# A change to a kernel

A Trainium2 kernel in Tile. Each change is traced through the code before it is run; then its result is given, and at the end why.

## The inputs

From the reference program:

~~~python
D_MODEL = 1024
BATCH = 1
SEQ = 512
DEPTH = 1
N_MEM = 256
RMS_EPS = 1e-6
GN_EPS = 1e-5
ATT_HEADS = 8
ATT_HEAD_DIM = 64
ATT_WIDTH = ATT_HEADS * ATT_HEAD_DIM
ROT_DIM = ATT_HEAD_DIM // 4
ROPE_THETA = 500000.0
DILATED_PATTERNS = ((128, 1), (512, 4), (2048, 16))
RET_HEADS = 4
RET_HEAD_DIM = 128
RET_WIDTH = RET_HEADS * RET_HEAD_DIM
RET_CHUNK = 128
RET_ROPE_THETA = 10000.0
MIX_WIDTH = ATT_WIDTH + RET_WIDTH
IN_PROJ_WIDTH = 3 * ATT_WIDTH + 4 * RET_WIDTH
XATT_HEADS = 4
XATT_HEAD_DIM = D_MODEL // XATT_HEADS
FFN_HIDDEN = -(-(8 * D_MODEL) // (3 * 256)) * 256
kernel_name = "hymba_dilated_retention_hybrid_layer"
_drawn_inputs = setup_inputs
def setup_inputs(seed: int = 0) -> dict:
    key = jax.random.key(seed)
    ks = jax.random.split(key, 20)
    def w(k, shape, fan_in):
        return jax.random.normal(k, shape, jnp.float32) * (fan_in ** -0.5)
    def gain(k, n):
        return 1.0 + 0.05 * jax.random.normal(k, (DEPTH, n), jnp.float32)
    return {
        "x": jax.random.normal(ks[0], (BATCH, SEQ, D_MODEL), jnp.float32),
        "mem": jax.random.normal(ks[1], (BATCH, N_MEM, D_MODEL), jnp.float32),
        "pre_mix_g": gain(ks[2], D_MODEL),
        "post_mix_g": gain(ks[3], D_MODEL),
        "w_in": w(ks[4], (DEPTH, D_MODEL, IN_PROJ_WIDTH), D_MODEL),
        "attn_gn_g": gain(ks[5], ATT_WIDTH),
        "ret_gn_g": gain(ks[6], RET_WIDTH),
        "w_out": w(ks[7], (DEPTH, MIX_WIDTH, D_MODEL), MIX_WIDTH),
        "pre_mem_g": gain(ks[8], D_MODEL),
        "post_mem_g": gain(ks[9], D_MODEL),
        "mem_norm_g": gain(ks[10], D_MODEL),
        "w_q_mem": w(ks[11], (DEPTH, D_MODEL, D_MODEL), D_MODEL),
        "w_kv_mem": w(ks[12], (DEPTH, D_MODEL, 2 * D_MODEL), D_MODEL),
        "w_o_mem": w(ks[13], (DEPTH, D_MODEL, D_MODEL), D_MODEL),
        "pre_ffn_g": gain(ks[14], D_MODEL),
        "post_ffn_g": gain(ks[15], D_MODEL),
        "w_gate_up": w(ks[16], (DEPTH, D_MODEL, 2 * FFN_HIDDEN), D_MODEL),
        "w_down": w(ks[17], (DEPTH, FFN_HIDDEN, D_MODEL), FFN_HIDDEN),
    }
def setup_inputs(seed=0):
    import zlib
    import numpy as np
    out = dict(_drawn_inputs(seed))
    spreads = {}
    factors = {'ret_gn_g': 2.731}
    for name, (base, spread) in spreads.items():
        noise = np.random.default_rng([zlib.crc32(name.encode()), seed]).standard_normal(out[name].shape)
        drawn = base * np.exp(spread * noise) if base else spread * noise
        out[name] = __import__('jax').numpy.asarray(drawn.astype(out[name].dtype))
    for name, factor in factors.items():
        out[name] = (out[name] * factor).astype(out[name].dtype)
    return out
~~~

## The kernel

This version passes the check below.

~~~python
import math
from contextlib import ExitStack
import numpy as np
import concourse.bass as bass
import concourse.tile as tile
from concourse import mybir
from concourse.masks import make_identity
from concourse._compat import with_exitstack
F32 = mybir.dt.float32
F32R = mybir.dt.float32r
BF16 = mybir.dt.bfloat16
I32 = mybir.dt.int32
AF = mybir.ActivationFunctionType
ALU = mybir.AluOpType
AX = mybir.AxisListType
P = 128
D = 1024
S = 512
NM = 256
KT = D // P
TB = S // P
AH, AD = 8, 64
RH, RD = 4, 128
ROT = 16
XH, XD = 4, 256
FF = 2816
FT = FF // P
EPS = 1e-6
GN_EPS = 1e-5
PATTERNS = ((128, 1), (512, 4), (2048, 16))
NEG = -1.0e30
@with_exitstack
def hybrid_layer(ctx, tc, t, out):
    nc = tc.nc
    cp = ctx.enter_context(tc.tile_pool(name="cp", bufs=1))
    up = ctx.enter_context(tc.tile_pool(name="up", bufs=20))
    rawp = ctx.enter_context(tc.tile_pool(name="rawp", bufs=2))
    wk = ctx.enter_context(tc.tile_pool(name="wk", bufs=4))
    sm = ctx.enter_context(tc.tile_pool(name="sm", bufs=4))
    psp = ctx.enter_context(tc.tile_pool(name="psp", bufs=8, space=bass.MemoryType.PSUM))
    cnt = [0]
    def uname(p):
        cnt[0] += 1
        return f"{p}{cnt[0]}"
    def bank(name):
        return psp.tile([P, 512], F32, tag="ps", name=uname(name))
    def unit(name, dt=F32):
        return up.tile([P, 2048], dt, tag="u", name=uname(name))
    def pair(name):
        return unit(name + "h", F32R), unit(name + "l", F32R)
    def work(name):
        return wk.tile([P, 512], F32, tag="w2k", name=uname(name))
    def row(name):
        return wk.tile([P, D], F32, tag="w4k", name=uname(name), bufs=2)
    def junk():
        return wk.tile([P, D], BF16, tag="junk", name=uname("junk"), bufs=1)
    def small(shape, name):
        big = math.prod(shape[1:]) > 8
        return sm.tile(shape, F32, tag="big" if big else "tiny", name=uname(name), bufs=2 if big else 40)
    def cut(pr, *idx):
        return pr[0][idx], pr[1][idx]
    def part(pr, c0, n):
        return pr[0][:, c0:c0 + n], pr[1][:, c0:c0 + n]
    def mm3(o, sta, mov, start, stop):
        (sh, sl), (mh, ml) = sta, mov
        nc.tensor.matmul(o, lhsT=sh, rhs=mh, start=start, stop=False)
        nc.tensor.matmul(o, lhsT=sh, rhs=ml, start=False, stop=False)
        nc.tensor.matmul(o, lhsT=sl, rhs=mh, start=False, stop=stop)
    def split(src, hi, lo, scale=None):
        if scale is None:
            nc.scalar.copy(hi, src)
            nc.vector.tensor_sub(lo, src, hi.bitcast(F32))
        else:
            nc.scalar.mul(hi, src, scale)
            nc.vector.scalar_tensor_tensor(lo, src, scale, hi.bitcast(F32), op0=ALU.mult, op1=ALU.subtract)
    def load(src, dst=None, cuts=1):
        raw = rawp.tile([P, 2048], F32, tag="raw", name=uname("raw"))
        w = pair("w")
        n = 2048 // cuts
        for i in range(cuts):
            c = slice(i * n, (i + 1) * n)
            nc.sync.dma_start(raw[:, c], src[:, c])
            split(raw[:, c], w[0][:, c], w[1][:, c])
        return w
    def rsqrt(v, n, name):
        y = small([P, n], name + "y")
        w = small([P, n], name + "w")
        nc.vector.tensor_scalar(y.bitcast(I32), v.bitcast(I32), -0.5, 1597463007.0, op0=ALU.mult, op1=ALU.add)
        for _ in range(3):
            nc.vector.tensor_mul(w, y, y)
            nc.vector.scalar_tensor_tensor(w, w, -0.5, v, op0=ALU.mult, op1=ALU.mult)
            nc.vector.scalar_tensor_tensor(y, w, 1.5, y, op0=ALU.add, op1=ALU.mult)
        return y
    def row_rstd(rows, n, width, name, eps=EPS):
        ss = small([P, n], name + "s")
        for i, r in enumerate(rows):
            nc.scalar.activation(junk()[:, :width], r, AF.Square, accum_out=ss[:, i:i + 1])
        v = small([P, n], name + "v")
        nc.vector.tensor_scalar(v, ss, 1.0 / width, eps, op0=ALU.mult, op1=ALU.add)
        return rsqrt(v, n, name)
    def load_rows(name):
        x = [unit("x") for _ in range(2)]
        for i in range(2):
            nc.sync.dma_start(x[i].rearrange("p (b d) -> p b d", b=2),
                              t["x"][i * 256:(i + 1) * 256, :].rearrange("(b p) d -> p b d", p=P))
        return [x[b // 2][:, (b % 2) * D:(b % 2 + 1) * D] for b in range(TB)]
    def load_gain(name):
        g = wk.tile([P, D], F32, tag="g", name=uname("g"), bufs=2)
        src = t[name]
        nc.sync.dma_start(g, bass.AP(tensor=src.tensor, offset=src.offset, ap=[[0, P], [1, D]]))
        return g
    def bcast_row(col, n, name):
        dst = work(name)
        ps = bank("bc")
        for b in range(n):
            dg = wk.tile([P, P], F32, tag="diag", name=uname("diag"), bufs=2)
            nc.vector.tensor_scalar_mul(dg, ident, col[:, b:b + 1])
            nc.tensor.matmul(ps[:, b * P:(b + 1) * P], lhsT=ones, rhs=dg, start=True, stop=True)
        nc.vector.tensor_copy(dst[:, :n * P], ps[:, :n * P])
        return dst[:, :n * P]
    gT = cp.tile([P, 3, KT], F32, name="gT")
    nc.sync.dma_start(gT, t["gT"])
    hT = [pair("hT") for _ in range(2)]
    def hx(k, c0, n):
        return part(hT[k // 4], (k % 4) * S + c0, n)
    def load_xT(k):
        raw = work("xraw")
        nc.sync.dma_start(raw, t["xT"][:, k, :])
        split(raw, *hx(k, 0, S), gT[:, 0, k:k + 1])
    w_rqk = []
    load_xT(0)
    ident = cp.tile([P, P], F32, name="ident")
    ones = cp.tile([P, P], F32, name="ones")
    w_rqk.append(load(t["w_in"][0], cuts=4))
    load_xT(1)
    nc.gpsimd.memset(ones, 1.0)
    make_identity(nc, ident)
    load_xT(2)
    load_xT(3)
    w_rqk.append(load(t["w_in"][1], cuts=2))
    for k in range(4, KT):
        load_xT(k)
    w_rqk.append(load(t["w_in"][2]))
    x = load_rows("x")
    w_rqk.append(load(t["w_in"][3]))
    rope = unit("rope").rearrange("p (c s) -> p c s", c=4)
    nc.sync.dma_start(rope, t["rope"])
    rqT, rkT = unit("rqT"), unit("rkT")
    pss = [bank("rqk") for _ in range(8)]
    def rqk(f, k):
        w = w_rqk[k // 2]
        mm3(pss[f], part(w, (k % 2) * D + f * P, P), hx(k, 0, S), k == 0, k == KT - 1)
    for k in range(4):
        for f in range(8):
            rqk(f, k)
    rstd0 = row_rstd(x, TB, D, "r0")
    rbc = None
    for f in range(8):
        for k in range(4, KT):
            rqk(f, k)
        ps = pss[f]
        if rbc is None:
            sc = work("sc")
            nc.scalar.copy(sc, ps)
            ps = sc
            pss[0] = None
            rbc = bcast_row(rstd0, TB, "rbc")
            for i in range(4):
                nc.gpsimd.tensor_mul(rope[:, i, :], rope[:, i, :], rbc)
        dst = (rqT if f % 2 == 0 else rkT)[:, (f // 2) * S:(f // 2 + 1) * S]
        t1, t2 = work("t1"), work("t2")
        nc.vector.tensor_mul(t1, ps, rope[:, 0, :])
        nc.vector.tensor_mul(t2[0:64], ps[64:128], rope[64:128, 1, :])
        nc.vector.tensor_mul(t2[64:128], ps[0:64], rope[0:64, 1, :])
        nc.gpsimd.tensor_add(dst, t1, t2)
    def tok_proj(c0, name, evict):
        ws = [load(t["w_in"][c0 + i]) for i in range(2)]
        def one(b):
            ps = bank(name)
            for k in range(KT):
                mm3(ps, hx(k, b * P, P), part(ws[k // 4], (k % 4) * 512, 512), k == 0, k == KT - 1)
            evict(b, ps)
        return [lambda b=b: one(b) for b in range(TB)]
    rv, rg = unit("rv"), unit("rg")
    def evict_rv(b, ps):
        nc.scalar.mul(rv[:, b * 512:(b + 1) * 512], ps, rstd0[:, b:b + 1])
    def evict_rg(b, ps):
        nc.scalar.activation(rg[:, b * 512:(b + 1) * 512], ps, AF.Silu, scale=rstd0[:, b:b + 1])
    for f in tok_proj(4, "rv", evict_rv):
        f()
    decay = unit("decay").rearrange("p (h s) -> p h s", h=RH)
    nc.sync.dma_start(decay, t["decay"])
    lmask = cp.tile([P, S], F32, name="lmask")
    nc.sync.dma_start(lmask, t["lmask"])
    for f in tok_proj(6, "rg", evict_rg):
        f()
    yT = [pair("yT") for _ in range(2)]
    def yx(k, c0, n):
        return part(yT[k // 4], (k % 4) * S + c0, n)
    def y_transposed(src, k):
        ps = bank("yt")
        for b in range(TB):
            nc.tensor.transpose(ps[:, b * P:(b + 1) * P], src[:, b * P:(b + 1) * P], ident)
        split(ps, *yx(k, 0, S), gT[:, 2, k:k + 1])
    off = [0, 512, 1024, 896]
    inn, ret = {}, {}
    def ret_inner(h):
        u = unit("innT")
        inn[h] = []
        for m in range(TB):
            n = S - m * P
            ps = bank("inn")
            nc.tensor.matmul(ps[:, :n], lhsT=rkT[:, h * S + m * P:h * S + (m + 1) * P],
                             rhs=rqT[:, h * S + m * P:(h + 1) * S], start=True, stop=True)
            it = u[:, off[m]:off[m] + n]
            nc.vector.tensor_mul(it, ps[:, :n], decay[:, h, :n])
            inn[h].append(it)
    def ret_outer(h):
        ro = bank("ro")
        st = small([P, TB, 6], "rst")
        mv = small([P, TB, 2], "rmv")
        for b in range(TB):
            for m in range(b + 1):
                nc.tensor.matmul(ro[:, b * P:(b + 1) * P], lhsT=inn[h][m][:, (b - m) * P:(b - m + 1) * P],
                                 rhs=rv[:, m * 512 + h * RD:m * 512 + (h + 1) * RD],
                                 start=m == 0, stop=m == b)
        del inn[h]
        for b in range(TB):
            nc.vector.bn_stats(st[:, b, :], ro[:, b * P:(b + 1) * P])
        for b in range(TB):
            nc.vector.bn_aggr(mv[:, b, :], st[:, b, :])
        v = small([P, TB], "rvv")
        nc.vector.tensor_scalar(v, mv[:, :, 1], GN_EPS, None, op0=ALU.add)
        rs = rsqrt(v, TB, "rr")
        z = work("rz")
        for b in range(TB):
            nc.vector.tensor_scalar(z[:, b * P:(b + 1) * P], ro[:, b * P:(b + 1) * P], mv[:, b, 0:1], rs[:, b:b + 1],
                                    op0=ALU.subtract, op1=ALU.mult)
        rgh = rg.rearrange("p (b h d) -> p b h d", b=TB, h=RH)[:, :, h, :]
        y = work("ry")
        nc.gpsimd.tensor_mul(y.rearrange("p (b d) -> p b d", b=TB), z.rearrange("p (b d) -> p b d", b=TB), rgh)
        ret[h] = y
    def ret_out(h):
        y_transposed(ret.pop(h), 4 + h)
    aqT, akT = unit("aqT"), unit("akT")
    av = unit("av")
    def head_proj(c0, dst, name):
        ws = {}
        def one(f):
            if f % 2 == 0:
                ws[f // 2] = load(t["w_in"][c0 + f // 2])
            w = ws[f // 2]
            ps = bank(name)
            for k in range(KT):
                mm3(ps, part(w, k * 256 + (f % 2) * P, P), hx(k, 0, S), k == 0, k == KT - 1)
            t1, t2 = work("t1"), work("t2")
            nc.vector.tensor_mul(t1, ps, rope[:, 2, :])
            for q in range(4):
                a, b = slice(q * 32, q * 32 + 32), slice((q ^ 1) * 32, (q ^ 1) * 32 + 32)
                nc.vector.tensor_mul(t2[a], ps[b], rope[b, 3, :])
            nc.gpsimd.tensor_add(dst[:, f * S:(f + 1) * S], t1, t2)
        return [lambda f=f: one(f) for f in range(4)]
    def evict_av(b, ps):
        nc.scalar.mul(av[:, b * 512:(b + 1) * 512], ps, rstd0[:, b:b + 1])
    scale = AD ** -0.5
    poff = [512 + 384, 1024, 512, 0]
    pts, pTs, oTb, lsum, ypair = {}, {}, {}, {}, {}
    def att_scores(h):
        pr, hh = h // 2, h % 2
        rows = slice(hh * 64, hh * 64 + 64)
        if hh == 0:
            lsum[pr] = small([P, TB, 2], "al")
        l = lsum[pr]
        pt = unit("p")
        mx = small([P, TB], "amx")
        nm = small([P, TB], "anm")
        bk = [bank("s") for _ in range(3)]
        for qb in (3, 2, 0, 1):
            n = (qb + 1) * P
            ps = bk[poff[qb] // 512][:, poff[qb] % 512:poff[qb] % 512 + n]
            nc.tensor.matmul(ps, lhsT=aqT[rows, pr * S + qb * P:pr * S + (qb + 1) * P],
                             rhs=akT[rows, pr * S:pr * S + n], start=True, stop=True)
            nc.vector.tensor_tensor_reduce(pt[:, poff[qb]:poff[qb] + n], ps, lmask[:, S - n:S], scale,
                                           -3.0e38, ALU.add, ALU.max, mx[:, qb:qb + 1])
        nc.vector.tensor_scalar_mul(nm, mx, -1.0)
        for qb in (3, 2, 0, 1):
            c = slice(poff[qb], poff[qb] + (qb + 1) * P)
            nc.scalar.activation(pt[:, c], pt[:, c], AF.Exp, bias=nm[:, qb:qb + 1], scale=1.0,
                                 accum_out=l[:, qb, hh:hh + 1])
        pts[h] = pt
    def att_transposes(h):
        pt = pts.pop(h)
        u = unit("pT")
        bk = [bank("ptr") for _ in range(3)]
        for kb in (0, 1, 3, 2):
            ps = bk[off[kb] // 512]
            for qb in range(kb, TB):
                o = off[kb] % 512 + (qb - kb) * P
                nc.tensor.transpose(ps[:, o:o + P], pt[:, poff[qb] + kb * P:poff[qb] + (kb + 1) * P], ident)
        nc.scalar.copy(u[:, 0:512], bk[0])
        nc.vector.tensor_copy(u[:, 512:1024], bk[1])
        nc.scalar.copy(u[:, 1024:1280], bk[2][:, :256])
        pTs[h] = u
    def att_values(h):
        pr, hh = h // 2, h % 2
        rows = slice(hh * 64, hh * 64 + 64)
        if hh == 0:
            oTb[pr] = bank("oT")
        u = pTs.pop(h)
        for kb in range(TB):
            nc.tensor.matmul(oTb[pr][rows, kb * P:S], lhsT=av[:, kb * 512 + h * AD:kb * 512 + (h + 1) * AD],
                             rhs=u[:, off[kb]:off[kb] + S - kb * P], start=kb == 0, stop=kb == TB - 1)
        if hh == 1:
            ot = work("ot")
            nc.scalar.copy(ot, oTb.pop(pr))
            oTb[pr] = ot
    def att_norm(pr):
        ot = oTb.pop(pr)
        l = lsum.pop(pr)
        ps = bank("otr")
        for b in range(TB):
            nc.tensor.transpose(ps[:, b * P:(b + 1) * P], ot[:, b * P:(b + 1) * P], ident)
        sq = work("sq")
        nc.scalar.activation(sq, ps, AF.Square)
        ss = small([P, TB, 2], "ass")
        nc.vector.tensor_reduce(ss, sq.rearrange("p (b h d) -> p b h d", b=TB, h=2), axis=AX.X, op=ALU.add)
        l2 = small([P, TB, 2], "al2")
        nc.vector.tensor_mul(l2, l, l)
        nc.vector.tensor_scalar_mul(l2, l2, EPS)
        v = small([P, TB * 2], "avv")
        nc.vector.scalar_tensor_tensor(v.rearrange("p (b h) -> p b h", b=TB), ss, 1.0 / AD, l2,
                                       op0=ALU.mult, op1=ALU.add)
        rs = rsqrt(v, TB * 2, "ar").rearrange("p (b h) -> p b h", b=TB)
        y = work("ya")
        nc.vector.tensor_tensor(y.rearrange("p (b h d) -> p b h d", b=TB, h=2),
                                ps.rearrange("p (b h d) -> p b h d", b=TB, h=2),
                                rs[:, :, :, None].to_broadcast([P, TB, 2, AD]), op=ALU.mult)
        ypair[pr] = y
    def att_out(pr):
        y_transposed(ypair.pop(pr), pr)
    mem = {}
    def mem_prepare():
        raw = rawp.tile([P, KT, NM], F32, tag="raw", name=uname("memTr"))
        nc.sync.dma_start(raw, t["memT"])
        m = pair("memT")
        for k in range(KT):
            split(raw[:, k, :], *part(m, k * NM, NM), gT[:, 1, k:k + 1])
        mem["T"] = m
        mrow = rawp.tile([P, 2, D], F32, tag="raw", name=uname("mrow"))
        nc.sync.dma_start(mrow, t["mem"].rearrange("(b p) d -> p b d", p=P))
        mem["r"] = row_rstd([mrow[:, b, :] for b in range(2)], 2, D, "rm")
        mem["bc"] = bcast_row(mem["r"], 2, "mbc")
        mem["k"], mem["v"] = pair("kT"), pair("vm")
    def mem_keys(f):
        if f % 2 == 0:
            mem["w"] = load(t["w_kv"][f // 2])
        ps = bank("mk")
        for k in range(KT):
            mm3(ps[:, :NM], part(mem["w"], k * 256 + (f % 2) * P, P), part(mem["T"], k * NM, NM), k == 0, k == KT - 1)
        kf = work("kf")
        nc.vector.tensor_mul(kf[:, :NM], ps[:, :NM], mem["bc"])
        hi, lo = part(mem["k"], f * NM, NM)
        nc.scalar.copy(hi, kf[:, :NM])
        nc.gpsimd.tensor_sub(lo, kf[:, :NM], hi.bitcast(F32))
    def mem_values(c, b):
        if b == 0:
            mem["w"] = [load(t["w_kv"][4 + 2 * c + i]) for i in range(2)]
        ps = bank("mv")
        for k in range(KT):
            mm3(ps, part(mem["T"], k * NM + b * P, P), part(mem["w"][k // 4], (k % 4) * 512, 512), k == 0, k == KT - 1)
        vf = work("vf")
        nc.scalar.mul(vf, ps, mem["r"][:, b:b + 1])
        hi, lo = part(mem["v"], b * D + c * 512, 512)
        nc.scalar.copy(hi, vf)
        nc.gpsimd.tensor_sub(lo, vf, hi.bitcast(F32))
    def weave(main, fill, every):
        main, fill = list(main), list(fill)
        done = 0
        for i, m in enumerate(main):
            m()
            while fill and done < (i + 1) * every:
                fill.pop(0)()
                done += 1
        return fill
    def steps(n, stages):
        r = []
        for i in range(n + len(stages) - 1):
            for s, fn in enumerate(stages):
                if 0 <= i - s < n:
                    r.append(lambda fn=fn, j=i - s: fn(j))
        return r
    aq = head_proj(8, aqT, "aq")
    ak = head_proj(10, akT, "ak")
    rest = weave(steps(RH, [ret_inner, ret_outer, ret_out]), aq + ak, 0.5)
    avs = tok_proj(12, "av", evict_av)
    for f in rest:
        f()
    att_scores(0)
    avs[0]()
    avs[1]()
    att_scores(1)
    avs[2]()
    att_transposes(0)
    avs[3]()
    mem_prepare()
    main = []
    for i in range(AH):
        if i + 2 < AH:
            main.append(lambda h=i + 2: att_scores(h))
        if i + 1 < AH:
            main.append(lambda h=i + 1: att_transposes(h))
        main.append(lambda h=i: att_values(h))
        if i % 2 == 0 and i >= 2:
            main.append(lambda p=i // 2 - 1: att_norm(p))
        if i % 2 == 1 and i >= 3:
            main.append(lambda p=i // 2 - 1: att_out(p))
    fill = [lambda f=f: mem_keys(f) for f in range(8)] + [lambda c=c, b=b: mem_values(c, b) for c in range(2) for b in range(2)]
    rest = weave(main, fill, 0.3)
    x = load_rows("x")
    g1 = load_gain("post_mix_g")
    rest.pop(0)()
    att_norm(3)
    w_out = {2: load(t["w_out"][2])}
    for f in rest:
        f()
    att_out(3)
    for c in (3, 0, 1):
        w_out[c] = load(t["w_out"][c])
    def residual(pss, b, g):
        ss = small([P, 2], "ps")
        z = row("z")
        for n in range(2):
            c = slice(n * 512, (n + 1) * 512)
            nc.scalar.activation(junk()[:, :512], pss[n], AF.Square, accum_out=ss[:, n:n + 1])
            nc.vector.tensor_mul(z[:, c], pss[n], g[:, c])
        v = small([P, 1], "pv")
        nc.vector.tensor_add(v, ss[:, 0:1], ss[:, 1:2])
        nc.vector.tensor_scalar(v, v, 1.0 / D, EPS, op0=ALU.mult, op1=ALU.add)
        rs = rsqrt(v, 1, "pr")
        for n in range(2):
            c = slice(n * 512, (n + 1) * 512)
            nc.vector.scalar_tensor_tensor(x[b][:, c], z[:, c], rs, x[b][:, c], op0=ALU.mult, op1=ALU.add)
    def normed(b, g):
        rs = row_rstd([x[b]], 1, D, "nr")
        h = row("h")
        nc.vector.scalar_tensor_tensor(h, x[b], rs, g, op0=ALU.mult, op1=ALU.mult)
        return h
    def transposed(src, dst, nt, c0):
        for half in range(2):
            ps = bank("tp")
            for j in range(4):
                k = half * 4 + j
                nc.tensor.transpose(ps[:, j * P:(j + 1) * P], src[:, k * P:(k + 1) * P], ident)
            d = [a.rearrange("p (k s) -> p k s", s=nt)[:, half * 4:half * 4 + 4, c0:c0 + P] for a in dst(half)]
            split(ps.rearrange("p (k s) -> p k s", k=4), *d)
    order = (4, 5, 6, 7, 0, 1, 2, 3)
    def out_proj(bs, lhs, ws, ks, name, outer):
        pss = {b: [bank(name) for _ in range(2)] for b in bs}
        def one(b, n, i):
            k = ks[i]
            mm3(pss[b][n], lhs(k, b), part(ws[k // 2], (k % 2) * D + n * 512, 512), i == 0, i == KT - 1)
        for c in range(outer):
            for b in bs:
                for n in range(2):
                    for i in (2 * c, 2 * c + 1):
                        one(b, n, i)
        for b in bs:
            for n in range(2):
                for i in range(2 * outer, KT):
                    one(b, n, i)
        return pss
    def y_lhs(k, b):
        return yx(k, b * P, P)
    g2 = load_gain("pre_mem_g")
    HT = 2
    h2 = {}
    def mix_half(hf):
        bs = (2 * hf, 2 * hf + 1)
        pss = out_proj(bs, y_lhs, w_out, order, "o1", 2)
        hs = []
        for b in bs:
            residual(pss[b], b, g1)
            hs.append(normed(b, g2))
        return hs
    def to_half(hs, hf, store):
        p = pair("hh")
        for i, h in enumerate(hs):
            transposed(h, lambda half: p, 256, i * P)
        store[hf] = p
    hs0 = mix_half(0)
    hs1 = mix_half(1)
    w_out.clear()
    wq = [load(t["w_q"][c]) for c in range(4)]
    to_half(hs0, 0, h2)
    qT, pT, oT = {}, {}, {}
    def query(hf, f):
        if f == 0:
            qT[hf] = pair("qT")
        ps = bank("q")
        for k in range(KT):
            mm3(ps[:, :256], part(wq[f // 2], k * 256 + (f % 2) * P, P), part(h2[hf], k * 256, 256), k == 0, k == KT - 1)
        split(ps[:, :256], *part(qT[hf], f * 256, 256))
    xs = XD ** -0.5
    pms = {}
    def x_scores(b):
        hf, c0 = b // 2, (b % 2) * P
        pm = row("pm")
        l = small([P, XH], "xl")
        mx = small([P, XH], "xm")
        nm = small([P, XH], "xn")
        rl = small([P, XH], "xr")
        kT = mem["k"]
        for hp in range(2):
            ps = bank("xs")
            for h in (2 * hp, 2 * hp + 1):
                for d in range(2):
                    f = 2 * h + d
                    mm3(ps[:, (h % 2) * NM:(h % 2 + 1) * NM], part(qT[hf], f * 256 + c0, P), part(kT, f * NM, NM),
                        d == 0, d == 1)
            c = slice(2 * hp, 2 * hp + 2)
            nc.vector.tensor_reduce(mx[:, c], ps.rearrange("p (h m) -> p h m", h=2), axis=AX.X, op=ALU.max)
            nc.vector.tensor_scalar_mul(nm[:, c], mx[:, c], -xs)
            for h in (2 * hp, 2 * hp + 1):
                nc.scalar.activation(pm[:, h * NM:(h + 1) * NM], ps[:, (h % 2) * NM:(h % 2 + 1) * NM], AF.Exp,
                                     bias=nm[:, h:h + 1], scale=xs, accum_out=l[:, h:h + 1])
            nc.vector.reciprocal(rl[:, c], l[:, c])
            for h in (2 * hp, 2 * hp + 1):
                m = slice(h * NM, (h + 1) * NM)
                nc.vector.tensor_scalar_mul(pm[:, m], pm[:, m], rl[:, h:h + 1])
        pms[b] = pm
    def x_transposes(b):
        hf = b // 2
        if b % 2 == 0:
            pT[hf] = pair("xpT")
        transposed(pms.pop(b), lambda half: pT[hf], 256, (b % 2) * P)
    def x_values(hf):
        oT[hf] = pair("oTx")
        v = mem["v"]
        for f in range(8):
            h = f // 2
            ps = bank("xo")
            for m in range(2):
                mm3(ps[:, :256], part(v, m * D + f * P, P), part(pT[hf], (2 * h + m) * 256, 256), m == 0, m == 1)
            split(ps[:, :256], *part(oT[hf], f * 256, 256))
        del pT[hf]
    def o_lhs(k, b):
        return part(oT[b // 2], k * 256 + (b % 2) * P, P)
    for f in range(8):
        query(0, f)
    to_half(hs1, 1, h2)
    for f in range(4):
        query(1, f)
    x_scores(0)
    query(1, 4)
    query(1, 5)
    x_scores(1)
    query(1, 6)
    query(1, 7)
    h2.clear()
    wo = [load(t["w_o"][c]) for c in range(4)]
    g3 = load_gain("post_mem_g")
    x_transposes(0)
    x_scores(2)
    x_transposes(1)
    x_scores(3)
    x_values(0)
    x_transposes(2)
    nat = tuple(range(KT))
    g4 = load_gain("pre_ffn_g")
    h3 = [pair("h3") for _ in range(2)]
    def mem_block(b):
        residual(out_proj((b,), o_lhs, wo, nat, "o2", 0)[b], b, g3)
        return normed(b, g4)
    def h3_block(h, b):
        transposed(h, lambda half: [a.rearrange("p (k s) -> p k s", k=4) for a in h3[half]], S, b * P)
    def to_h3(h, b):
        for half in range(2):
            ps = bank("tp")
            for j in range(4):
                k = half * 4 + j
                nc.tensor.transpose(ps[:, j * P:(j + 1) * P], h[:, k * P:(k + 1) * P], ident)
            d = [a.rearrange("p (k s) -> p k s", k=4)[:, :, b * P:(b + 1) * P] for a in h3[half]]
            split(ps.rearrange("p (k s) -> p k s", k=4), *d)
    h = mem_block(0)
    x_transposes(3)
    x_values(1)
    ha = mem_block(1)
    to_h3(h, 0)
    hb = mem_block(2)
    to_h3(ha, 1)
    hc = mem_block(3)
    af = []
    def gx(k, c0, n):
        return part(h3[k // 4], (k % 4) * S + c0, n)
    def gate_up(w, pg, pu, c0, n):
        for j, ps in enumerate((pg, pu)):
            for k in range(KT):
                mm3(ps[:, c0:c0 + n], part(w, k * 256 + j * P, P), gx(k, c0, n), k == 0, k == KT - 1)
    def swish(f, pg, pu):
        sg = work("sg")
        nc.scalar.activation(sg, pg, AF.Silu)
        if f % 4 == 0:
            af.append(unit("af"))
        nc.vector.tensor_mul(af[-1][:, (f % 4) * S:(f % 4 + 1) * S], sg, pu)
    first = []
    for f in range(2):
        w, pg, pu = load(t["w_gu"][f]), bank("g"), bank("u")
        gate_up(w, pg, pu, 0, 256)
        if f == 0:
            to_h3(hb, 2)
        first.append((w, pg, pu))
    to_h3(hc, 3)
    for f, (w, pg, pu) in enumerate(first):
        gate_up(w, pg, pu, 256, 256)
        swish(f, pg, pu)
    first.clear()
    for f in range(2, FT):
        w, pg, pu = load(t["w_gu"][f]), bank("g"), bank("u")
        gate_up(w, pg, pu, 0, S)
        swish(f, pg, pu)
    g5 = load_gain("post_ffn_g")
    aT = {}
    def split_a(i):
        hi, lo = pair("a")
        for j in range(min(4, FT - 4 * i)):
            c = slice(j * S, (j + 1) * S)
            nc.scalar.copy(hi[:, c], af[i][:, c])
            nc.gpsimd.tensor_sub(lo[:, c], af[i][:, c], hi[:, c].bitcast(F32))
        aT[i] = hi, lo
    pss = [[bank("dn") for _ in range(2)] for _ in range(TB)]
    NL = 4
    def down(b, n, k, w):
        mm3(pss[b][n], part(aT[k // 4], (k % 4) * S + b * P, P), part(w, (k % 2) * D + n * 512, 512),
            k == 0, k == FT - 1)
    for c in range(FT // 2 - NL):
        if c % 2 == 0:
            split_a(c // 2)
        w = load(t["w_dn"][c])
        for b in range(TB):
            for n in range(2):
                for k in (2 * c, 2 * c + 1):
                    down(b, n, k, w)
    for i in range(len(af)):
        if i not in aT:
            split_a(i)
    ws = [load(t["w_dn"][c]) for c in range(FT // 2 - NL, FT // 2)]
    for b in range(TB):
        for n in range(2):
            for k in range(FT - 2 * NL, FT):
                down(b, n, k, ws[(k - (FT - 2 * NL)) // 2])
        residual(pss[b], b, g5)
        for n in range(2):
            c = slice(n * 512, (n + 1) * 512)
            nc.sync.dma_start(out[b * P:(b + 1) * P, c], x[b][:, c])
def _constants():
    f = np.float32
    pos = np.arange(S).astype(f)
    def table(dim, theta):
        inv = (f(theta) ** (-(np.arange(0, dim, 2).astype(f) / f(dim)))).astype(f)
        ang = pos[:, None] * inv[None, :]
        return np.cos(ang).astype(f), np.sin(ang).astype(f)
    rope = np.zeros((P, 4, S), f)
    cos, sin = table(RD, 10000.0)
    rope[:64, 0], rope[64:, 0] = cos.T, cos.T
    rope[:64, 1], rope[64:, 1] = sin.T, -sin.T
    cos, sin = table(ROT, 500000.0)
    rope[:, 2] = 1.0
    for r in (0, 64):
        rope[r:r + 8, 2], rope[r + 32:r + 40, 2] = cos.T, cos.T
        rope[r:r + 8, 3], rope[r + 32:r + 40, 3] = sin.T, -sin.T
    log_g = np.log(f(1.0) - f(2.0) ** (f(-5.0) - np.arange(RH, dtype=f))).astype(f)
    rel = np.arange(S, dtype=f)[None, :] - np.arange(P, dtype=f)[:, None]
    decay = np.where(rel[:, None, :] >= 0, np.exp(log_g[None, :, None] * np.maximum(rel, 0)[:, None, :]), 0)
    decay = decay * RD ** -0.5
    d = np.arange(P)[:, None] + (S - P) - np.arange(S)[None, :]
    cnt = sum(((d >= 0) & (d <= w) & (d % r == 0)).astype(np.int64) for w, r in PATTERNS)
    lmask = np.where(cnt > 0, np.log(np.maximum(cnt, 1)) / AD ** -0.5, NEG)
    return {"rope": rope, "decay": np.ascontiguousarray(decay, f), "lmask": np.ascontiguousarray(lmask, f)}
def _layout(inp):
    a = {k: np.asarray(v) for k, v in inp.items()}
    def cols(w, c0):
        return w[:, c0:c0 + 256].reshape(KT, P, 256).transpose(1, 0, 2).reshape(P, 2048)
    def tiles(w, ca, cb):
        return np.concatenate([w[:, ca:ca + P].reshape(KT, P, P), w[:, cb:cb + P].reshape(KT, P, P)], axis=2) \
            .transpose(1, 0, 2).reshape(P, 2048)
    def wide(w, c0, half):
        return w[half * 512:(half + 1) * 512, c0:c0 + 512].reshape(4, P, 512).transpose(1, 0, 2).reshape(P, 2048)
    def rows(w):
        n = w.shape[0] // 256
        return w.reshape(n, 2, P, w.shape[1]).transpose(0, 2, 1, 3).reshape(n, P, 2048)
    wi = a["w_in"][0]
    rqk = np.concatenate([wi[:, c0 + h * P:c0 + (h + 1) * P] for h in range(RH) for c0 in (1536, 2048)], axis=1)
    dims = np.concatenate([np.arange(0, 8), np.arange(16, 40), np.arange(8, 16), np.arange(40, 64)])
    perm = np.concatenate([h * AD + dims for h in range(AH)])
    w_in = list(rows(rqk))
    for c0 in (2560, 3072):
        w_in += [wide(wi, c0, 0), wide(wi, c0, 1)]
    for c0 in (0, 512):
        w = wi[:, c0:c0 + 512][:, perm]
        w_in += [cols(w, 0), cols(w, 256)]
    w_in += [wide(wi, 1024, 0), wide(wi, 1024, 1)]
    kv = a["w_kv_mem"][0]
    w_kv = [cols(kv, 256 * c) for c in range(4)]
    for c0 in (1024, 1536):
        w_kv += [wide(kv, c0, 0), wide(kv, c0, 1)]
    gu = a["w_gate_up"][0]
    w_gu = [tiles(gu, f * P, FF + f * P) for f in range(FT)]
    x = a["x"][0]
    mem = a["mem"][0]
    gT = np.stack([a["pre_mix_g"][0], a["mem_norm_g"][0],
                   np.concatenate([a["attn_gn_g"][0], a["ret_gn_g"][0]])])
    return {
        "x": x, "xT": x.T.reshape(KT, P, S).transpose(1, 0, 2),
        "mem": mem, "memT": mem.T.reshape(KT, P, NM).transpose(1, 0, 2),
        "gT": gT.reshape(3, KT, P).transpose(2, 0, 1),
        "w_in": np.stack(w_in), "w_kv": np.stack(w_kv), "w_out": rows(a["w_out"][0]),
        "w_q": np.stack([cols(a["w_q_mem"][0], 256 * c) for c in range(4)]), "w_o": rows(a["w_o_mem"][0]),
        "w_gu": np.stack(w_gu), "w_dn": rows(a["w_down"][0]),
        "post_mix_g": a["post_mix_g"], "pre_mem_g": a["pre_mem_g"], "post_mem_g": a["post_mem_g"],
        "pre_ffn_g": a["pre_ffn_g"], "post_ffn_g": a["post_ffn_g"],
    }
def kernel(**inputs):
    import concourse.bacc as _bacc
    import concourse.tile as _tile
    from concourse.bass_utils import run_bass_kernel_spmd as _run
    nc = _bacc.Bacc("TRN2", target_bir_lowering=False, num_devices=1)
    arrays, aps = {}, {}
    for name, v in {**_layout(inputs), **_constants()}.items():
        v = np.ascontiguousarray(v)
        arrays[f"in_{name}"] = v
        aps[name] = nc.dram_tensor(f"in_{name}", v.shape, mybir.dt.from_np(v.dtype), kind="ExternalInput").ap()
    out = nc.dram_tensor("out_0", (S, D), F32, kind="ExternalOutput").ap()
    with _tile.TileContext(nc) as tc:
        hybrid_layer(tc, aps, out)
    r = _run(nc, [arrays], core_ids=[0])
    return r.results[0]["out_0"].reshape(1, S, D)
~~~

## The check

Each version is built for the chip and then run in the instruction-level simulator with its race detector on. The run must end, and the outputs must be finite and agree with the reference within bounds. A version can fail by a data race, a semaphore race, a deadlock, NaN or inf, wrong values, a read of memory that it has not written, or a refusal by the build. The simulator fills memory that was never written with NaN and refuses most reads of bytes that still belong to an earlier tile. Tile gives a tile its slot at its first write; tiles of one tag take their slots in the order in which the code first writes them, while other ready work may be reordered; a deadlock over slots is found when the kernel is built.

## Change 1, to the kernel above

~~~diff
--- before.py
+++ after.py
@@ -73,18 +73,44 @@
         else:
             nc.scalar.mul(hi, src, scale)
             nc.vector.scalar_tensor_tensor(lo, src, scale, hi.bitcast(F32), op0=ALU.mult, op1=ALU.subtract)
-    def load(src, dst=None, cuts=1):
+    chunks = [(name, i) for name, idx in (
+        ("w_in", range(14)), ("w_kv", range(8)), ("w_out", (2, 3, 0, 1)), ("w_q", range(4)), ("w_o", range(4)),
+        ("w_gu", range(FT)), ("w_dn", range(FT // 2))) for i in idx]
+    loaded = {}
+    def load(pieces=1):
+        key = chunks.pop(0)
+        src = t[key[0]][key[1]]
         raw = rawp.tile([P, 2048], F32, tag="raw", name=uname("raw"))
         w = pair("w")
-        n = 2048 // cuts
-        for i in range(cuts):
+        n = 2048 // pieces
+        for i in range(pieces):
             c = slice(i * n, (i + 1) * n)
             nc.sync.dma_start(raw[:, c], src[:, c])
+        n = 2048 // max(2, pieces)
+        for i in range(max(2, pieces)):
+            c = slice(i * n, (i + 1) * n)
             split(raw[:, c], w[0][:, c], w[1][:, c])
-        return w
+        loaded[key] = w
+    def take(name, i, ahead=2):
+        while (name, i) not in loaded:
+            load()
+        while chunks and len(loaded) - 1 < ahead:
+            load()
+        return loaded.pop((name, i))
+    def ahead(name, i):
+        while (name, i) in chunks:
+            load()
     def rsqrt(v, n, name):
         y = small([P, n], name + "y")
         w = small([P, n], name + "w")
+        if n == 1:
+            nv = small([P, 1], name + "n")
+            nc.vector.tensor_scalar(y.bitcast(I32), v.bitcast(I32), -0.5, 1597463007.0, op0=ALU.mult, op1=ALU.add)
+            nc.vector.tensor_scalar_mul(nv, v, -0.5)
+            for _ in range(3):
+                nc.vector.tensor_scalar(w, y, y, nv, op0=ALU.mult, op1=ALU.mult)
+                nc.vector.tensor_scalar(y, w, 1.5, y, op0=ALU.add, op1=ALU.mult)
+            return y
         nc.vector.tensor_scalar(y.bitcast(I32), v.bitcast(I32), -0.5, 1597463007.0, op0=ALU.mult, op1=ALU.add)
         for _ in range(3):
             nc.vector.tensor_mul(w, y, y)
@@ -127,24 +153,27 @@
         raw = work("xraw")
         nc.sync.dma_start(raw, t["xT"][:, k, :])
         split(raw, *hx(k, 0, S), gT[:, 0, k:k + 1])
-    w_rqk = []
-    load_xT(0)
     ident = cp.tile([P, P], F32, name="ident")
     ones = cp.tile([P, P], F32, name="ones")
-    w_rqk.append(load(t["w_in"][0], cuts=4))
-    load_xT(1)
     nc.gpsimd.memset(ones, 1.0)
     make_identity(nc, ident)
+    load_xT(0)
+    load(4)
+    load_xT(1)
     load_xT(2)
     load_xT(3)
-    w_rqk.append(load(t["w_in"][1], cuts=2))
+    load(2)
     for k in range(4, KT):
         load_xT(k)
-    w_rqk.append(load(t["w_in"][2]))
+    load()
     x = load_rows("x")
-    w_rqk.append(load(t["w_in"][3]))
+    load()
+    w_rqk = [take("w_in", i, 0) for i in range(4)]
     rope = unit("rope").rearrange("p (c s) -> p c s", c=4)
     nc.sync.dma_start(rope, t["rope"])
+    warm = bank("warm")
+    for _ in range(12):
+        nc.tensor.matmul(warm[:, :P], lhsT=ones, rhs=ones, start=True, stop=True)
     rqT, rkT = unit("rqT"), unit("rkT")
     pss = [bank("rqk") for _ in range(8)]
     def rqk(f, k):
@@ -173,12 +202,17 @@
         nc.vector.tensor_mul(t2[0:64], ps[64:128], rope[64:128, 1, :])
         nc.vector.tensor_mul(t2[64:128], ps[0:64], rope[0:64, 1, :])
         nc.gpsimd.tensor_add(dst, t1, t2)
+    w_rqk.clear()
     def tok_proj(c0, name, evict):
-        ws = [load(t["w_in"][c0 + i]) for i in range(2)]
+        ws = []
         def one(b):
+            if b == 0:
+                ws[:] = [take("w_in", c0, 1), take("w_in", c0 + 1, 2)]
             ps = bank(name)
             for k in range(KT):
                 mm3(ps, hx(k, b * P, P), part(ws[k // 4], (k % 4) * 512, 512), k == 0, k == KT - 1)
+            if b == TB - 1:
+                ws.clear()
             evict(b, ps)
         return [lambda b=b: one(b) for b in range(TB)]
     rv, rg = unit("rv"), unit("rg")
@@ -242,14 +276,27 @@
         ret[h] = y
     def ret_out(h):
         y_transposed(ret.pop(h), 4 + h)
-    aqT, akT = unit("aqT"), unit("akT")
+    qk = [unit("qk", F32R) for _ in range(4)]
+    kl = unit("kl", F32R)
     av = unit("av")
-    def head_proj(c0, dst, name):
+    ha, hb = slice(0, 64), slice(64, 128)
+    def split_q(f, v):
+        for i, (h, g) in enumerate(((ha, hb), (hb, ha))):
+            o = qk[f][:, i * S:(i + 1) * S]
+            nc.scalar.copy(o[h], v[h])
+            nc.vector.tensor_sub(o[g], v[h], o[h].bitcast(F32))
+    def split_k(f, v):
+        for i, (h, g) in enumerate(((ha, hb), (hb, ha))):
+            o = qk[f][:, (2 + i) * S:(3 + i) * S]
+            nc.scalar.copy(o[h], v[h])
+            nc.vector.tensor_sub(kl[h, f * S:(f + 1) * S], v[h], o[h].bitcast(F32))
+            nc.scalar.copy(o[g], o[h].bitcast(F32))
+    def head_proj(c0, store, name):
         ws = {}
         def one(f):
             if f % 2 == 0:
-                ws[f // 2] = load(t["w_in"][c0 + f // 2])
-            w = ws[f // 2]
+                ws[0] = take("w_in", c0 + f // 2)
+            w = ws[0]
             ps = bank(name)
             for k in range(KT):
                 mm3(ps, part(w, k * 256 + (f % 2) * P, P), hx(k, 0, S), k == 0, k == KT - 1)
@@ -258,12 +305,14 @@
             for q in range(4):
                 a, b = slice(q * 32, q * 32 + 32), slice((q ^ 1) * 32, (q ^ 1) * 32 + 32)
                 nc.vector.tensor_mul(t2[a], ps[b], rope[b, 3, :])
-            nc.gpsimd.tensor_add(dst[:, f * S:(f + 1) * S], t1, t2)
+            nc.gpsimd.tensor_add(t1, t1, t2)
+            store(f, t1)
         return [lambda f=f: one(f) for f in range(4)]
     def evict_av(b, ps):
         nc.scalar.mul(av[:, b * 512:(b + 1) * 512], ps, rstd0[:, b:b + 1])
     scale = AD ** -0.5
     poff = [512 + 384, 1024, 512, 0]
+    sbank = [(2, 0), (2, 256), (1, 0), (0, 0)]
     pts, pTs, oTb, lsum, ypair = {}, {}, {}, {}, {}
     def att_scores(h):
         pr, hh = h // 2, h % 2
@@ -277,10 +326,12 @@
         bk = [bank("s") for _ in range(3)]
         for qb in (3, 2, 0, 1):
             n = (qb + 1) * P
-            ps = bk[poff[qb] // 512][:, poff[qb] % 512:poff[qb] % 512 + n]
-            nc.tensor.matmul(ps, lhsT=aqT[rows, pr * S + qb * P:pr * S + (qb + 1) * P],
-                             rhs=akT[rows, pr * S:pr * S + n], start=True, stop=True)
-            nc.vector.tensor_tensor_reduce(pt[:, poff[qb]:poff[qb] + n], ps, lmask[:, S - n:S], scale,
+            nn = max(n, 256)
+            c = qk[pr][:, hh * S + qb * P:hh * S + (qb + 1) * P]
+            ps = bk[sbank[qb][0]][:, sbank[qb][1]:sbank[qb][1] + nn]
+            nc.tensor.matmul(ps, lhsT=c, rhs=qk[pr][:, (2 + hh) * S:(2 + hh) * S + nn], start=True, stop=False)
+            nc.tensor.matmul(ps, lhsT=c[rows], rhs=kl[rows, pr * S:pr * S + nn], start=False, stop=True)
+            nc.vector.tensor_tensor_reduce(pt[:, poff[qb]:poff[qb] + n], ps[:, :n], lmask[:, S - n:S], scale,
                                            -3.0e38, ALU.add, ALU.max, mx[:, qb:qb + 1])
         nc.vector.tensor_scalar_mul(nm, mx, -1.0)
         for qb in (3, 2, 0, 1):
@@ -353,7 +404,7 @@
         mem["k"], mem["v"] = pair("kT"), pair("vm")
     def mem_keys(f):
         if f % 2 == 0:
-            mem["w"] = load(t["w_kv"][f // 2])
+            mem["w"] = take("w_kv", f // 2, 1)
         ps = bank("mk")
         for k in range(KT):
             mm3(ps[:, :NM], part(mem["w"], k * 256 + (f % 2) * P, P), part(mem["T"], k * NM, NM), k == 0, k == KT - 1)
@@ -364,7 +415,7 @@
         nc.gpsimd.tensor_sub(lo, kf[:, :NM], hi.bitcast(F32))
     def mem_values(c, b):
         if b == 0:
-            mem["w"] = [load(t["w_kv"][4 + 2 * c + i]) for i in range(2)]
+            mem["w"] = [take("w_kv", 4 + 2 * c + i, i) for i in range(2)]
         ps = bank("mv")
         for k in range(KT):
             mm3(ps, part(mem["T"], k * NM + b * P, P), part(mem["w"][k // 4], (k % 4) * 512, 512), k == 0, k == KT - 1)
@@ -389,14 +440,14 @@
                 if 0 <= i - s < n:
                     r.append(lambda fn=fn, j=i - s: fn(j))
         return r
-    aq = head_proj(8, aqT, "aq")
-    ak = head_proj(10, akT, "ak")
+    aq = head_proj(8, split_q, "aq")
+    ak = head_proj(10, split_k, "ak")
     rest = weave(steps(RH, [ret_inner, ret_outer, ret_out]), aq + ak, 0.5)
     avs = tok_proj(12, "av", evict_av)
     for f in rest:
         f()
+    avs[0]()
     att_scores(0)
-    avs[0]()
     avs[1]()
     att_scores(1)
     avs[2]()
@@ -420,22 +471,23 @@
     g1 = load_gain("post_mix_g")
     rest.pop(0)()
     att_norm(3)
-    w_out = {2: load(t["w_out"][2])}
+    ahead("w_out", 2)
     for f in rest:
         f()
     att_out(3)
-    for c in (3, 0, 1):
-        w_out[c] = load(t["w_out"][c])
+    w_out = {c: take("w_out", c, 0) for c in (2, 3, 0, 1)}
     def residual(pss, b, g):
         ss = small([P, 2], "ps")
         z = row("z")
+        v = small([P, 1], "pv")
         for n in range(2):
             c = slice(n * 512, (n + 1) * 512)
             nc.scalar.activation(junk()[:, :512], pss[n], AF.Square, accum_out=ss[:, n:n + 1])
+            if n == 0:
+                nc.vector.tensor_scalar(v, ss[:, 0:1], 1.0 / D, EPS, op0=ALU.mult, op1=ALU.add)
+            else:
+                nc.vector.tensor_scalar(v, ss[:, 1:2], 1.0 / D, v, op0=ALU.mult, op1=ALU.add)
             nc.vector.tensor_mul(z[:, c], pss[n], g[:, c])
-        v = small([P, 1], "pv")
-        nc.vector.tensor_add(v, ss[:, 0:1], ss[:, 1:2])
-        nc.vector.tensor_scalar(v, v, 1.0 / D, EPS, op0=ALU.mult, op1=ALU.add)
         rs = rsqrt(v, 1, "pr")
         for n in range(2):
             c = slice(n * 512, (n + 1) * 512)
@@ -490,7 +542,7 @@
     hs0 = mix_half(0)
     hs1 = mix_half(1)
     w_out.clear()
-    wq = [load(t["w_q"][c]) for c in range(4)]
+    wq = [take("w_q", c, 0) for c in range(4)]
     to_half(hs0, 0, h2)
     qT, pT, oT = {}, {}, {}
     def query(hf, f):
@@ -557,7 +609,7 @@
     query(1, 6)
     query(1, 7)
     h2.clear()
-    wo = [load(t["w_o"][c]) for c in range(4)]
+    wo = [take("w_o", c, 0) for c in range(4)]
     g3 = load_gain("post_mem_g")
     x_transposes(0)
     x_scores(2)
@@ -604,7 +656,7 @@
         nc.vector.tensor_mul(af[-1][:, (f % 4) * S:(f % 4 + 1) * S], sg, pu)
     first = []
     for f in range(2):
-        w, pg, pu = load(t["w_gu"][f]), bank("g"), bank("u")
+        w, pg, pu = take("w_gu", f), bank("g"), bank("u")
         gate_up(w, pg, pu, 0, 256)
         if f == 0:
             to_h3(hb, 2)
@@ -615,7 +667,7 @@
         swish(f, pg, pu)
     first.clear()
     for f in range(2, FT):
-        w, pg, pu = load(t["w_gu"][f]), bank("g"), bank("u")
+        w, pg, pu = take("w_gu", f), bank("g"), bank("u")
         gate_up(w, pg, pu, 0, S)
         swish(f, pg, pu)
     g5 = load_gain("post_ffn_g")
@@ -635,7 +687,7 @@
     for c in range(FT // 2 - NL):
         if c % 2 == 0:
             split_a(c // 2)
-        w = load(t["w_dn"][c])
+        w = take("w_dn", c)
         for b in range(TB):
             for n in range(2):
                 for k in (2 * c, 2 * c + 1):
@@ -643,7 +695,7 @@
     for i in range(len(af)):
         if i not in aT:
             split_a(i)
-    ws = [load(t["w_dn"][c]) for c in range(FT // 2 - NL, FT // 2)]
+    ws = [take("w_dn", c, 0) for c in range(FT // 2 - NL, FT // 2)]
     for b in range(TB):
         for n in range(2):
             for k in range(FT - 2 * NL, FT):
~~~

### Trace

1. Hunks in order.
- `load`/`take`/`ahead`: fixed `chunks` order, lookahead, at least two splits per chunk; tags "raw" (2 slots) and "u" (20 slots).
- `rsqrt` n==1: pointer-scalar form, one more "tiny" tile.
- Prologue: memset moved up, `take(...,0)`, `warm` bank with 12 matmuls ("ps", 8 slots).
- `tok_proj`: takes at b==0, lookahead 1 then 2.
- `aqT, akT` (2 units) become `qk[0..3]` and `kl` (5 units, F32R); `split_q`, `split_k`.
- `head_proj`: `take` with lookahead 2, in-place add, `store`.
- `att_scores`: `sbank`, two F32R matmuls per query block.
- `mem_keys`, `mem_values`, w_out, w_q, w_o, w_gu, w_dn: `take`.
- `avs[0]()` moved before `att_scores(0)`; `residual` folds `v`.

2. Arithmetic. `rsqrt` n==1: w = y·y·(−0.5v), y = (w+1.5)·y, the same Newton step; both pointers are fp32. `residual`: v = ss0/D + EPS, then ss1/D + v, which equals (ss0+ss1)/D + EPS; n=0 writes v before n=1 reads it.

3. `warm` reads `ones`, written by the memset above it. It has no reader, so its slot frees after its matmuls; `pss[7]` takes the eighth-then-recycled slot. No cycle arises.

4. Score layout. Head hh=0: o rows 0:64 hold q hi, rows 64:128 q lo; the k block holds k hi in both halves; `kl` rows 0:64 hold k lo. First matmul gives qh·kh + ql·kh; `c[rows]` with `kl[rows]` adds qh·kl. For hh=1, h=hb, so hi sits in rows 64:128, matching `rows`. In `tensor_sub(o[g], v[h], o[h]...)` both inputs start on the same partition. Bank 2: qb=0 columns 0:256 closes its group before qb=1 opens 256:512, so the cleared bits harm nothing. Columns up to 512 of each k block and `kl` are written before `att_scores(0)`.

5. The "u" pool: each chunk costs 2 units, and lookahead makes them live early. Does the count pass 20 while a holder needs the waiting tile? Chunks c0..c13 are w_in.
After the rqk loop: hT 4, rope 1, rqT, rkT 2 = 7 (x and c0..c3 are dead).
rv, b=0: `take(4,1)` loads c4, c5; `take(5,2)` loads c6, c7: 15, plus rv 16. c4, c5 die: 12. decay 13.
rg, b=0: `take(6,1)` loads nothing (len 2−1=1); `take(7,2)` loads c8, c9: 17, rg 18. c6, c7 die: 14.
Live at the weave: hT4, rope, rqT, rkT, rv, rg, decay, c8, c9 = 14.

6. Weave order. main is inner0, inner1, outer0, inner2, outer1, out0, inner3, outer2, out1, outer3, out2, out3; with `every`=0.5 a fill follows i=0,2,4,6,8,10: aq0, aq1, aq2, aq3, ak0, ak1. ak2, ak3 remain in `rest`.
- inner0: 15. aq0: `take(8)` has {8,9}, len−1=1<2, loads c10: 17. qk0: 18.
- inner1: 19. outer0 frees inn0: 18. aq1: qk1 19; c8 dies: 17.
- inner2 18; outer1 17. aq2: `take(9)` loads c11: 19. qk2: 20.
- out0 is `y_transposed(..., 4)`, writing `yx(4,...)` = yT[1], a new pair: 22 wanted.

7. Which units can free without out0's split finishing? inn2 frees after outer2, which reads only inn2, rv, rg and its own tiles. c9 frees after aq3's matmuls, which read c9 and hT and need a bank. These are later code, but they are not "u" first writes, so Tile may schedule them ahead. rqT and rkT are read last by inner3's matmuls, which need only banks; decay frees only after inner3, and inner3's `innT` is a "u" first write placed after yT[1]. So inn2 (1) and c9 (2) alone give 3 units against yT[1] hi, lo and inn3, which is 3.

8. Do other tags block those? Tiles of one tag are first written in code order. The "ps" order is: yt (out0), inn ×4 (inner3), aq bank (aq3), ro (outer2). The fill after i=6 is aq3, so aq3 precedes outer2. Banks: yt is held until the split, inner3's four banks are held until inn3 has a slot, aq3 takes the sixth, ro the seventh. Within 8, provided earlier banks free. aq2's bank frees after its t1, t2 muls.
Tag "w2k" has 4 slots. Live at out0: ry0 (read by the out0 transposes, which need only yt: frees), ry1 (held until out1), aq2's t1, t2 (free after split_q into qk2), and rbc, dead since the rope muls. Then aq3's t1, t2, rz, ry2: aq3 t1 is held until qk3 gets a unit; t2 frees after the add. ry1, t1, rz, ry2 = 4. inn2's release needs only outer2's matmuls, and c9's only aq3's matmuls. Both can run.

9. So a slot order exists: yT[1] 2 and inn3 1 take the three freed units: count 20 (hT4, rope, rqT, rkT, rv, rg, decay =10; c10, c11 =4; qk0..2 =3; yT[1] 2; inn3 1). inner3 completes: rqT, rkT, decay free: 17. qk3: 18. out1 writes yT[1]. ak0: `take(10)` has {10,11}, loads c12: 20. `kl`: 21 wanted; inn3 frees after outer3's matmuls (bank ro follows ak0's bank), and rv too. Later code again supplies it: 19 with kl. rg frees after outer3: 18. ak1: c10 dies: 16. ak2: `take(11)` loads c13: 18; ak3 kills c11 and rope: 15 (hT4, qk4, kl, yT[1] 2, c12, c13).

10. Attention. avs0: `take(12,1)` loads none; `take(13,2)` loads kv0, kv1: 19; av 20. `att_scores(0)` pt: 21 wanted. hT, c12, c13 free only after avs[3] matmuls. Banks in order: av0, s×3 (held until pt exists), av1, s×3 of `att_scores(1)`, av2, ptr×3, av3. The six "s" banks hold for pt0, pt1; av0, av1, av2 evict and free, leaving two. ptr bank writes are transposes reading pt0, which has no slot, and they precede av3's bank in tag order. So av3's matmuls cannot start until pt0 is written.

11. Recount at that point: hT 4, qk 4, kl 1, yT[1] 2, c12 2, c13 2, kv0 2, kv1 2, av 1 = 20. Readers still to come: hT, c12, c13 by av3; qk, kl by all scores; kv0, kv1 by `mem_keys`; yT by out_proj; av by att_values. qk0 is also read by `att_scores(1)`, whose matmuls have banks (s×6 plus one cycling): qk0's last readers are those matmuls, which need no pt. Their banks precede ptr. So qk0 frees: pt0 gets it, correcting step 10. Then the transposes run; three s banks free after pt0's reduces, ptr takes banks, av3 gets one after (3 s + 3 ptr + 1 = 7), freeing 8 units. The cycle opens.

12. Later phases. After av3: qk1..3, kl, yT[1] 2, kv 4, av, pt0, pt1, pT0 = 14; memT 2: 16; pt2, pT1, kT 2 near 19–20 as pt0, pT0 and qk tiles drain; lookahead 1 keeps two kv chunks. vm arrives after keys, when qk have mostly gone. FFN: h3 4, x 2, three chunks 6, af up to 6 = 18; first phase has four chunks (8 units) with mem, wo, oT dying on earlier work. Down: x2, af6, a 2, three chunks 6: 16; final four chunks 8, aT 3–5: 6, x2, af freed: fits.

13. Weighing. No arithmetic fault was found. The pool reaches 20 three times and each escape needs later matmuls hoisted ahead on TensorE: steps 7–9 and 11. That depends on the scheduler reordering; at step 11 `att_scores(1)` frees qk0, at step 7 aq3 frees c9. A slot deadlock is the main risk, then a refusal of the F32R row-tile matmul; the partial-K matmul into the same bank follows a full-array one. The printed lines close each cycle, so a pass is forecast, narrowly.

Verdict before the run: it passes the check (chance of passing: 50 in 100).

### Result

The version deadlocked.

~~~text
DeadlockException: Deadlock detected!
Tile g553_3463 (needed by I-3464, InstDMACopy from kernel.py::136) is waiting for a slot of tag 'g' of pool 'wk' (bufs=2); all of that tag's slots are held by g383_2279, g414_2443.
Tile p209_1370 (needed by I-1378, InstCustomDveAnt from kernel.py::334) is waiting for a slot of tag 'u' of pool 'up' (bufs=20); all of that tag's slots are held by av108_742, hTh1_75, hTh3_77, hTl2_76, hTl4_78, kl107_741, qk103_737, qk104_738, qk105_739, qk106_740, wh174_1100, wh193_1242, wh202_1328, wh205_1336, wl175_1101, wl194_1243, wl203_1329, wl206_1337, yTh101_735, yTl102_736.
Tile raw280_1739 (needed by I-1742, InstDMACopy from kernel.py::88) is waiting for a slot of tag 'raw' of pool 'rawp' (bufs=2); all of that tag's slots are held by memTr228_1511, mrow231_1531.
If the tiles on a line above must be live at the same time, raise bufs= for their tag or give some of them another tag.
  line 785, in kernel: with _tile.TileContext(nc) as tc:
~~~

## Trying a fix

The "u" line names av, hT (4), kl, qk (4), yT (2) and four weight pairs (8): 20 slots, the holders counted in step 11. The waiting tile is `pt` of `att_scores(0)`, first written by its reduces. Step 11 expects qk[0] to free without it, wrongly: `sbank` puts qb=0 and qb=1 in bank 2, and Tile orders qb=1's matmul behind qb=0's reduce, because two engines touch that bank. That reduce needs `pt`, and qb=1's matmul reads qk[0]. hT and w_in 12, 13 wait for `avs[3]`, whose bank follows the transposes of `pt`. What set it off is `take("w_in", c0 + 1, 2)`, which loads w_kv 0 and 1 before the scores. A repair must leave two slots, for heads 0 and 1; one chunk less of lookahead there supplies them.

~~~diff
--- before.py
+++ after.py
@@ -208,5 +208,5 @@
         def one(b):
             if b == 0:
-                ws[:] = [take("w_in", c0, 1), take("w_in", c0 + 1, 2)]
+                ws[:] = [take("w_in", c0, 1), take("w_in", c0 + 1, 1)]
             ps = bank(name)
             for k in range(KT):
~~~

Only w_kv 0 is then loaded early: 18 slots with av, and the two `pt` tiles make 20. Both heads' scores finish, qk[0] frees for pT, and `avs[3]` releases eight. w_kv 1 comes in `mem_keys(0)`, where about 18 are live. In the weave w_in 9 loads at aq0 instead, with unchanged counts afterwards. Later phases recount to at most 20. The unrun F32R score matmuls and race checks remain the main risk. Chance of passing: 77 in 100.

The patched version passed the check.

The run confirms that one chunk less of lookahead opens the cycle; nothing was run on a chip. It is a cure, for the check, and gives up the early load of w_kv 1 and, since `tok_proj` serves rv and rg too, some prefetch there. "must leave two slots": by the code one could do, since the transposes of head 0 release its `pt` for head 1. Another place, not run: issue both bank-2 matmuls before the qb=0 reduce.

## Why change 1 failed

The rule is from the Trainium skill, PSUM — Partial Sum Buffer: two engines collide in one bank and quadrant even on disjoint columns, so Tile orders such pairs. A score matmul can therefore wait for a reduce, and through it for a slot in another pool. Before the change `poff` already put qb=2 and qb=0 in one bank, but `att_scores(0)` came with 12 units held, so its `pt` had room. The lookahead alone did not set it off: of the eight units more, w_kv 0 and 1 are four, `qk` and `kl` in place of `aqT` and `akT` are three, and `av`, which `avs[0]()` now writes before `pt`, is one.

On a chip. The build stops while the instructions are being ordered, so no program exists and nothing reaches a chip.

The trace in hindsight. Step 10 had the cycle, and step 11 undid it: "qk0's last readers are those matmuls, which need no pt." It assumed that a score matmul needs only a free bank. Step 4 saw the shared bank but tested only the written-bits, not the order between engines.

So "The cycle opens" and step 13's "at step 11 `att_scores(1)` frees qk0" and "The printed lines close each cycle" are false for the failing version. The escapes of steps 7 to 9 held, since the build got as far as `p209`. Step 13's second risk, the F32R score matmuls, is not what the message reports, and the patched version passed with those lines unchanged.

To carry over. When prefetch or wider tiles fill a pool tag to its `bufs` and the escape rests on a holder's last readers running early, list every dependency of those readers, including the order against another engine's access to the same PSUM bank and the first-write order of the bank tag. If every escape leads back to the waiting tile, the build deadlocks.
